# A change to a kernel

A Trainium2 kernel in raw Bass. Each change is traced through the code before it is run; then its result is given, and at the end why.

## The inputs

From the reference program:

~~~python
D_MODEL = 2048
BATCH = 1
SEQ = 256
DEPTH = 1
DEC_BATCH = 8
DEC_SEQ = 1
PAST_LEN = 1024
PAGE_SIZE = 128
N_HEADS = 8
HEAD_DIM = 64
V_DIM = 2 * HEAD_DIM
ATTN_QK = N_HEADS * 2 * HEAD_DIM
ATTN_WIDTH = N_HEADS * V_DIM
D_CONV = 1024
CONV_WIDTH = 3
D_FF = 5632
ROPE_THETA = 500000.0
ROT_DIM = HEAD_DIM // 4
Q_BLOCK = 128
LN_EPS = 1e-5
NEG_INF = -1e30
DEEPNORM_ALPHA = (2.0 * DEPTH) ** 0.25
DEEPNORM_BETA = (8.0 * DEPTH) ** -0.25
SPLIT_SIZES = (ATTN_QK, ATTN_QK, ATTN_WIDTH, D_CONV, D_CONV, D_CONV, D_MODEL, D_MODEL)
SPLIT_OFFSETS = [int(o) for o in np.cumsum(SPLIT_SIZES)[:-1]]
D_IN = int(sum(SPLIT_SIZES))
kernel_name = 'hybrid_diffattn_shortconv_macaron_deepnorm_step'
_drawn_inputs = setup_inputs
def setup_inputs(seed: int = 0) -> dict:
    key = jax.random.key(seed)
    ks = jax.random.split(key, 24)
    n_pages = PAST_LEN // PAGE_SIZE
    n_used = DEC_BATCH * n_pages
    n_pool = n_used + (n_used + 3) // 4
    def nrm(k, shape, scale):
        return jax.random.normal(k, shape, jnp.float32) * scale
    return {
        'x_prompt': nrm(ks[0], (BATCH, SEQ, D_MODEL), 1.0),
        'x_sample': nrm(ks[1], (DEC_BATCH, DEC_SEQ, D_MODEL), 1.0),
        'cache_k': nrm(ks[2], (DEPTH, n_pool, PAGE_SIZE, N_HEADS, V_DIM), 1.0),
        'cache_v': nrm(ks[3], (DEPTH, n_pool, PAGE_SIZE, N_HEADS, V_DIM), 1.0),
        'state_conv': nrm(ks[4], (DEPTH, DEC_BATCH, CONV_WIDTH - 1, D_CONV), 1.0),
        'page_table': jax.random.permutation(ks[5], n_pool)[:n_used].reshape(DEC_BATCH, n_pages).astype(jnp.int32),
        'ln_g': 1.0 + nrm(ks[6], (DEPTH, 3, D_MODEL), 0.02),
        'ln_b': nrm(ks[7], (DEPTH, 3, D_MODEL), 0.02),
        'ffn1_w_gate': nrm(ks[8], (DEPTH, D_MODEL, D_FF), D_MODEL ** -0.5),
        'ffn1_w_up': nrm(ks[9], (DEPTH, D_MODEL, D_FF), D_MODEL ** -0.5),
        'ffn1_w_down': nrm(ks[10], (DEPTH, D_FF, D_MODEL), D_FF ** -0.5 * DEEPNORM_BETA),
        'w_in': nrm(ks[11], (DEPTH, D_MODEL, D_IN), D_MODEL ** -0.5),
        'conv_w': nrm(ks[12], (DEPTH, CONV_WIDTH, D_CONV), CONV_WIDTH ** -0.5),
        'lambda_q1': nrm(ks[13], (DEPTH, HEAD_DIM), 0.1),
        'lambda_k1': nrm(ks[14], (DEPTH, HEAD_DIM), 0.1),
        'lambda_q2': nrm(ks[15], (DEPTH, HEAD_DIM), 0.1),
        'lambda_k2': nrm(ks[16], (DEPTH, HEAD_DIM), 0.1),
        'subln_g': 1.0 + nrm(ks[17], (DEPTH, V_DIM), 0.02),
        'w_attn_out': nrm(ks[18], (DEPTH, ATTN_WIDTH, D_MODEL), ATTN_WIDTH ** -0.5 * DEEPNORM_BETA),
        'w_conv_out': nrm(ks[19], (DEPTH, D_CONV, D_MODEL), D_CONV ** -0.5 * DEEPNORM_BETA),
        'w_o': nrm(ks[20], (DEPTH, D_MODEL, D_MODEL), D_MODEL ** -0.5 * DEEPNORM_BETA),
        'ffn2_w_gate': nrm(ks[21], (DEPTH, D_MODEL, D_FF), D_MODEL ** -0.5),
        'ffn2_w_up': nrm(ks[22], (DEPTH, D_MODEL, D_FF), D_MODEL ** -0.5),
        'ffn2_w_down': nrm(ks[23], (DEPTH, D_FF, D_MODEL), D_FF ** -0.5 * DEEPNORM_BETA),
    }
def setup_inputs(seed=0):
    import zlib
    import numpy as np
    out = dict(_drawn_inputs(seed))
    spreads = {}
    factors = {'lambda_q1': 7.841, 'lambda_k1': 8.0, 'lambda_q2': 7.725, 'lambda_k2': 8.0, 'subln_g': 8.0}
    for name, (base, spread) in spreads.items():
        noise = np.random.default_rng([zlib.crc32(name.encode()), seed]).standard_normal(out[name].shape)
        drawn = base * np.exp(spread * noise) if base else spread * noise
        out[name] = __import__('jax').numpy.asarray(drawn.astype(out[name].dtype))
    for name, factor in factors.items():
        out[name] = (out[name] * factor).astype(out[name].dtype)
    return out
~~~

## The kernel

This version passes the check below. Parts that the changes do not touch are left out, as marked.

~~~python
from contextlib import ExitStack, contextmanager
import numpy as np
import concourse.bass as bass
from concourse import mybir
ALU = mybir.AluOpType
ACT = mybir.ActivationFunctionType
F32 = mybir.dt.float32
F32R = mybir.dt.float32r
I32 = mybir.dt.int32
AX = mybir.AxisListType.X
P = 128
D = 2048
T = 256
B = 8
N = T + B
F = 5632
HEADS, HD, VD = 8, 64, 128
DC = 1024
PAGE, PAGES = 128, 8
DT, FT, AT = D // P, F // P, DC // P
KC, MC = 2, 4
RING = 4
LEAD = 3
WC = MC * P
# ... lines 25 to 28 left out
SCALE = HD ** -0.5
NEG = -1e30
ROT = 8
SLOTS = PAGES + 1
PT = 2
QUARTERS = 4
class Count:
    def __init__(self, n=0):
        self.n, self.term = n, 0
    def __call__(self, ahead=0):
        return self.term + (self.n + ahead)
    def add(self, by=1):
        self.n += by
        return self()
@contextmanager
def loop(eng, times, *steps):
    with eng.Fori(0, times) as i:
        starts = [c.n for c, _ in steps]
        for c, s in steps:
            c.term = i * s
        yield i
        for (c, s), n in zip(steps, starts):
            assert c.n == n + s, (c.n, n, s)
    for (c, s), n in zip(steps, starts):
        c.term, c.n = 0, n + times * s
# ... lines 54 to 56 left out
        self.landed = [Count() for _ in range(RING)]
        self.tiles = Count()
        self.chunks = Count(RING)
        self.out = [Count(MC), Count(MC)]
    def steps(self, chunks):
        return ((self.split, 2 * chunks), *((slot, 16 * 2 * chunks // RING) for slot in self.landed),
                (self.tiles, 2 * (MC - 1)), (self.chunks, 2 * chunks), (self.out[0], MC), (self.out[1], MC))
    def skip_panel(self, banks, chunks):
        self.tiles.add(MC - 1)
        self.chunks.add(chunks)
        self.out[banks].add(MC)
def program(nc, a, out):
    with ExitStack() as ctx:
        def sem(name):
            return ctx.enter_context(nc.semaphore(name))
        top = nc.sbuf_base
        end = nc.sbuf_usable_end
        def at(name, shape, dt=F32, offset=None):
            nonlocal top
            size = int(np.prod(shape[1:])) * 4
            if offset is None:
                top = -(-top // 32) * 32
                offset, top = top, top + size
            assert offset + size <= end, (name, offset, size, end)
            return nc.alloc_sbuf_tensor_at(name, shape, dt, offset=offset)
        TILE = N * 4
        x_at = (top + 31) // 32 * 32
        x_hi = at("x_hi", [P, DT, N], F32R)
        x_lo = at("x_lo", [P, DT, N], F32R)
# ... lines 86 to 90 left out
        ident = at("ident", [P, P])
        ones = at("ones", [P, P])
# ... lines 93 to 95 left out
        conv_w = at("conv_w", [P, 3, AT])
        conv_state = at("conv_state", [P, AT, B, 2])
        rope_cs = at("rope_cs", [P, 2, 3, ROT])
        subln = at("subln", [P, 1])
        lam_in = at("lam_in", [HD, 4])
        lam_prod = at("lam_prod", [HD, 2])
# ... lines 102 to 107 stand in the diff
        mean = at("mean", [P, N])
        mean_sq = at("mean_sq", [P, N])
        rstd = at("rstd", [P, N])
        eps = at("eps", [P, 2])
        warm = at("warm", [P, 1])
        area = (top + 31) // 32 * 32
# ... lines 114 to 116 left out
        top = area
        o_all = at("o_all", [P, HEADS, N])
        scores = at("scores", [P, B, SLOTS, 2 * HEADS])
        k_ring = at("k_ring", [P, 2, DC])
        qb_at = (top + 31) // 32 * 32
        q_bcast = at("q_bcast", [P, B, DC])
        m_hi = at("m_hi", [P, DT, N], F32R, qb_at)
        m_lo = at("m_lo", [P, DT, N], F32R, qb_at + DT * TILE)
        v_s = at("v_s", [B, DC])
        assert 2 * DT * TILE <= (B + 1) * DC * 4
# ... lines 127 to 155 stand in the diff
        o_sq = at("o_sq", [P, AT, N], F32, c_at + 2 * AT * TILE)
        kr_at = qb_at - 2 * DC * 4
        s_max = at("s_max", [P, P], F32, kr_at)
        s_diag = at("s_diag", [P, P], F32, kr_at + 512)
        s_rec = at("s_rec", [P, P], F32, kr_at + 1024)
        s_attn = at("s_attn", [P, B, SLOTS, HEADS], F32, kr_at + 1536)
# ... lines 162 to 166 left out
        ps = ctx.enter_context(nc.psum_tensor("ps", [P, 8, 512], F32))
# ... lines 168 to 177 left out
        out_of = [sem("out_of_banks0"), sem("out_of_banks1")]
# ... lines 179 to 183 left out
        lam_prod_ready = sem("lam_prod_ready")
        lam_sum = sem("lam_sum")
        lam_exp = sem("lam_exp")
# ... lines 187 to 195 left out
        ln_out = sem("ln_out")
        turned = sem("turned")
        tok_ready = sem("tok_ready")
        roped = sem("roped")
# ... lines 200 to 208 stand in the diff
        sc_max = sem("sc_max")
        sc_exp = sem("sc_exp")
        at_ready = sem("at_ready")
        at_turned = sem("at_turned")
        att_ready = sem("att_ready")
        pv_done = sem("pv_done")
        o_ready = sem("o_ready")
        conv_done = sem("conv_done")
        conv_new_ready = sem("conv_new_ready")
        conv_hi = sem("conv_hi")
        yc_ready = sem("yc_ready")
# ... lines 220 to 242 left out
        kv_stored = sem("kv_stored")
        conv_stored = sem("conv_stored")
        y_stored = sem("y_stored")
        q_scratch = nc.dram_tensor("q_scratch", [B, DC], F32, kind="Internal").ap()
        block = ctx.enter_context(nc.Block())
        K_CH, H_CH, A_CH = DT // KC, FT // KC, AT // KC
        FFN_PAIRS = F // WC
        OUT_PAIRS = D // WC // 2
        C_PAIRS = 3 * DC // (2 * WC)
# ... lines 252 to 257 stand in the diff
            n = Count()
            pages = Count()
            def chunk(w, k0, col):
                sp.wait_ge(w_lo_ready, n.add())
                s = (n.n - 1) % RING
                src = w[k0 * P:(k0 + KC) * P, bass.ds(col, WC)].rearrange("(k p) n -> p k n", p=P)
                sp.dma_start(w_raw[:, s], src).then_inc(w_landed[s], 16)
# ... lines 265 to 280 left out
            def page(cache, p, dst):
                return sp.dma_start(dst, cache[0, bass.ds(p, 1)].rearrange("a k h e -> (a k) (h e)"))
            def w_in_pair(i, seq=None):
                ids = None if seq is None else page_numbers(seq)
                for p in range(2):
                    for c in range(K_CH):
                        chunk(a["w_in"][0], KC * c, i * (2 * WC) + p * WC)
                        if seq is not None and c % 2 == 1:
                            j = (p * K_CH + c) // 2
                            sp.wait_ge(k_free, pages.add())
                            page(a["cache_k"], ids[j], k_ring[:, j % 2]).then_inc(k_landed[j % 2], 16)
            ffn(a["ffn1_w_gate"][0], a["ffn1_w_up"][0], a["ffn1_w_down"][0])
# ... lines 293 to 303 stand in the diff
                ids = page_numbers(b)
                for j in range(PAGES):
                    sp.wait_ge(w_lo_ready, n.add())
                    s = (n.n - 1) % RING
                    page(a["cache_v"], ids[j], w_raw[:, s].rearrange("p k n -> p (k n)")).then_inc(w_landed[s], 16)
# ... lines 309 to 323 left out
        def _(pool):
            nc.gpsimd.memset(ones[:], 1.0).then_inc(made, 1)
            nc.gpsimd.memset(ident[:], 0.0).then_inc(made, 1)
# ... lines 327 to 330 left out
            nc.gpsimd.affine_select(out=ident[:], in_=ident[:], compare_op=ALU.not_equal, fill=1.0, base=0,
                                    pattern=[[-1, P]], channel_multiplier=1).then_inc(made, 1)
            for j in (0, 2):
                nc.gpsimd.affine_select(out=mask[:, j], in_=mask[:, j], compare_op=ALU.is_ge, fill=NEG, base=0,
                                        pattern=[[-1, P]], channel_multiplier=1).then_inc(made, 1)
            pool.dma_start(page_ids[:], a["page_table"]).then_inc(page_ids_in, 16)
# ... lines 337 to 342 stand in the diff
            uses = [Count(), Count()]
            def panel(banks, hi, lo, chunks, after=None, ready=None):
                for c in range(chunks):
                    if after is not None and c > 0:
                        after(c - 1)
                    pe.wait_ge(w_lo_ready, n.add() + RING)
                    s = (n.n - 1) % RING
                    if ready is not None:
                        pe.wait_ge(x_ready, ready + c + 1)
                    for m in range(MC):
                        acc = ps[:, 4 * banks + m, 0:N]
                        if c == 0:
                            pe.wait_ge(out_of[banks], uses[banks].add())
                        for k in range(KC):
                            kt = c * KC + k
                            wh, wl = w_hi[:, s, k, m * P:(m + 1) * P], w_lo[:, s, k, m * P:(m + 1) * P]
                            nc.tensor.matmul(acc, wh, hi[:, kt], start=(kt == 0), stop=False)
                            nc.tensor.matmul(acc, wh, lo[:, kt], start=False, stop=False)
                            mm = nc.tensor.matmul(acc, wl, hi[:, kt], start=False, stop=(kt == chunks * KC - 1))
                        if m == MC - 1:
                            mm.then_inc(w_used, 1)
                        elif c == chunks - 1:
                            mm.then_inc(tile_done, 1)
                if after is not None:
                    after(chunks - 1)
            def pairs(times, hi, lo, chunks, ready=None):
                with loop(pe, times, (n, 2 * chunks), (uses[0], MC), (uses[1], MC)):
                    for banks in range(2):
                        panel(banks, hi, lo, chunks, ready=ready if banks == 0 else None)
            def pair(hi, lo, chunks, ready=None):
                for banks in range(2):
                    panel(banks, hi, lo, chunks, ready=ready if banks == 0 else None)
# ... lines 375 to 383 left out
            def out_and_norm(k, hi, lo, chunks):
# ... lines 385 to 395 left out
                panel(1, hi, lo, chunks, after=most_tiles)
                for m in range(MC):
                    pe.wait_ge(out_of[1], uses[1](m + 1))
                    mm = all_features(0, y[:, DT - MC + m], False, m == MC - 1)
                mm.then_inc(ln_sums, 1)
                for m in range(MC):
# ... lines 402 to 418 stand in the diff
            for banks in range(2):
                pe.sem_inc(out_of[banks], MC)
            pe.wait_ge(made, MADE)
# ... lines 422 to 473 stand in the diff
            pe.wait_ge(ss_max1, 1)
            nc.tensor.transpose(ps[:, 7, 0:P], s_max[:], ident[:]).then_inc(ss_turned, 1)
            panel(0, yc_hi, yc_lo, A_CH)
            pe.wait_ge(ss_diag, 1)
            nc.tensor.matmul(ps[:, 7, 0:P], ones[:], s_diag[:], start=True, stop=True).then_inc(ss_bcast, 1)
# ... lines 479 to 481 left out
            pe.wait_ge(out_of[0], uses[0](MC))
            nc.tensor.matmul(ps[:, 0, 0:P], ones[:], s_max[:], start=True, stop=True).then_inc(ss_den, 1)
# ... lines 484 to 486 left out
            def page_values(b):
# ... lines 488 to 494 left out
                for j in range(PAGES):
                    pe.wait_ge(w_lo_ready, n.add() + RING)
                    s = (n.n - 1) % RING
                    for w in (w_hi, w_lo):
                        for c in range(KC):
                            mm = nc.tensor.matmul(ps[0:2 * HEADS, rest + c], s_weights[:, b, j].rearrange("p c h -> p (c h)"),
# ... lines 501 to 535 left out
        def _(sc):
# ... lines 537 to 539 left out
            def split_hi(times):
                for _ in range(times):
                    s = n.n % RING
                    sc.wait_ge(w_used, n(1))
                    sc.wait_ge(w_landed[s], at_.landed[s].add(16))
                    n.add()
                    nc.scalar.activation(w_hi[:, s], w_raw[:, s], ACT.Copy).then_inc(w_hi_ready, 1)
            def take_out(banks, chunks, func, dst):
                at_.chunks.add(chunks)
                for m in range(MC):
                    if m < MC - 1:
                        sc.wait_ge(tile_done, at_.tiles.add())
                    else:
                        sc.wait_ge(w_used, at_.chunks())
                    nc.scalar.activation(dst(m), ps[:, 4 * banks + m, 0:N], func).then_inc(out_of[banks], 1)
                    out_n[banks].add()
# ... lines 556 to 573 left out
            def out_and_norm(k, chunks):
# ... lines 575 to 590 left out
                nc.scalar.activation(rstd[:], mean_sq[:], ACT.Sqrt, bias=eps[:, 0:1]).then_inc(ln_std, 1)
                for i in range(DT // KC):
                    sc.wait_ge(ln_scaled, (k - 1) * DT // KC + i + 1)
                    for t in range(KC * i, KC * (i + 1)):
                        g, b = ln_g[:, k - 1, t:t + 1], ln_b[:, k - 1, t:t + 1]
                        ins = nc.scalar.activation(y_norm[:, t], y[:, t], ACT.Identity, bias=b, scale=g)
                        if k < NORMS:
                            ins = nc.scalar.activation(x_hi[:, t], y[:, t], ACT.Identity, bias=b, scale=g)
                    ins.then_inc(ln_out, 1)
            def z_pair(tile, func=ACT.Copy):
                for banks in range(2):
# ... lines 602 to 618 stand in the diff
            for i, q in enumerate(quarters):
                sc.dma_start(y_norm[:, q, 0:T], x_prompt[:, q]).then_inc(x_in[i], 16)
                if i == 0:
                    sc.dma_start(y_norm[:, :, T:N], a["x_sample_t"].rearrange("(t p) n -> p t n", p=P)).then_inc(xs_in, 16)
            for i, q in enumerate(quarters):
# ... lines 624 to 626 left out
                nc.scalar.activation(x_hi[:, q], y_norm[:, q], ACT.Copy).then_inc(x_hi_ready, 1)
                if i < LEAD:
                    split_hi(1)
            sc.wait_ge(made, MADE)
# ... lines 631 to 688 stand in the diff
            split_hi(A_CH)
            sc.wait_ge(ss_attn, 1)
            nc.scalar.activation(s_weights[:, :, :, 0], s_attn[:, :, 0:PAGES], ACT.Copy).then_inc(pv_weights_hi, 1)
            at_.chunks.add(2 * A_CH)
            for b in range(B):
                split_hi(PAGES + (0 if b == 0 else 1))
                sc.wait_ge(w_used, at_.chunks.add(1 + PAGES))
                if b > 0:
                    sc.wait_ge(seq_turned, b)
                bank = 4 if b < B // 2 else 0
# ... lines 699 to 707 left out
            nc.scalar.activation(sq[:, 0:2048], ps[:, 4:8].rearrange("p b n -> p (b n)"), ACT.Sqrt,
                                 bias=eps[:, 1:2], scale=1.0 / VD).then_inc(o_std, 1)
            nc.scalar.activation(sq[:, 2048:], ps[:, 0, 0:AT * N - 2048], ACT.Sqrt,
                                 bias=eps[:, 1:2], scale=1.0 / VD).then_inc(o_std, 1)
# ... lines 712 to 723 left out
        def _(v):
# ... lines 725 to 729 left out
            def then(ins):
                ins.then_inc(dve_step, 1)
                v.wait_ge(dve_step, own.add())
            def split_lo(times, page=None):
                for _ in range(times):
                    s = n.n % RING
                    v.wait_ge(w_hi_ready, n.add())
                    at_.landed[s].add(16)
                    V.tensor_tensor(w_lo[:, s], w_raw[:, s], w_hi[:, s].bitcast(F32), ALU.subtract).then_inc(w_lo_ready, 1)
                    if page is not None and n.n % 2 == 0:
                        page()
# ... lines 741 to 814 left out
            def ffn(norm):
                with loop(v, FFN_PAIRS, *at_.steps(K_CH), (panels_h, 1)) as i:
                    split_lo(2 * K_CH - 1)
                    at_.skip_panel(0, K_CH)
                    for m in range(MC):
                        v.wait_ge(out_of[0], out_n[0](m + 1 - MC))
                        wait_tile(m, K_CH)
                        V.tensor_tensor(hid[:, m], hid[:, m], ps[:, MC + m, 0:N], ALU.mult).then_inc(out_of[1], 1)
                    out_n[1].add(MC)
                    split_lo(1)
                    v.wait_ge(h_hi_ready, panels_h.add())
                    V.tensor_tensor(h_lo[:, bass.ds(i * MC, MC)], hid[:],
                                    h_hi[:, bass.ds(i * MC, MC)].bitcast(F32), ALU.subtract).then_inc(h_ready, 1)
                out_and_norm(norm, H_CH, 0.5 / ALPHA)
            def z_pair(page=None):
# ... lines 830 to 847 stand in the diff
                for rows, j0, j1 in ((P, 0, PT), (B, PT, PT + 1)):
                    w = j1 - j0
                    x = qk_tok[0:rows, j0:j1].rearrange("p j (g d) -> p j g d", d=HD)
                    x1, x2 = x[:, :, :, 0:ROT], x[:, :, :, ROT:2 * ROT]
                    cos, sin = (rope_cs[0:rows, f, j0:j1].rearrange("p j (a r) -> p j a r", a=1)
                                .broadcast_to([rows, w, 16, ROT]) for f in range(2))
# ... lines 854 to 859 left out
                    ins = V.tensor_tensor(x2, t[2], t[3], ALU.add)
# ... lines 861 to 875 left out
            for c in range(2):
                V.tensor_tensor(lam_prod[:, c:c + 1], lam_in[:, 2 * c:2 * c + 1], lam_in[:, 2 * c + 1:2 * c + 2],
                                ALU.mult).then_inc(lam_prod_ready, 1)
            V.tensor_scalar(neg_eye[:], ident[0:B, 0:B], -NEG, NEG, ALU.mult, ALU.add)
            then(V.tensor_scalar(subln[:], subln[:], 1.0 - LAMBDA_INIT, None, ALU.mult))
            ffn(norm=1)
# ... lines 882 to 898 stand in the diff
            then(V.tensor_reduce(s_tmp[:, 0], q_s[:].rearrange("p (g d) -> p g d", d=HD), AX, ALU.add))
            new = scores[0:B, :, PAGES]
            then(V.tensor_tensor(new, s_tmp[:, 0:1].broadcast_to([B, B, 16]),
# ... lines 902 to 970 stand in the diff
                v.wait_ge(out_of[banks], out_n[banks]())
            def conv_gated(banks, t0, chunks):
                for m in range(MC):
                    wait_tile(m, chunks)
                    g = sig[:, 1, t0 + m]
                    V.tensor_tensor(g, g, ps[:, 4 * banks + m, 0:N], ALU.mult).then_inc(out_of[banks], 1)
                    out_n[banks].add()
            v.wait_ge(k_free, 2 + B * PAGES)
            V.tensor_reduce(s_max[:].rearrange("p (b c) -> p b c", b=B), scores[:].rearrange("p b s c -> p b c s"),
                            AX, ALU.max).then_inc(ss_max1, 1)
# ... lines 981 to 1092 left out
~~~

## The check

Each version is built for the chip and then run in the instruction-level simulator with its race detector on. The run must end, and the outputs must be finite and agree with the reference within bounds. A version can fail by a data race, a semaphore race, a deadlock, NaN or inf, wrong values, a read of memory that it has not written, or a refusal by the build. The simulator fills memory that was never written with NaN and refuses most reads of bytes that still belong to an earlier tile.

## Change 1, to the kernel above

~~~diff
--- before.py
+++ after.py
@@ -102,6 +102,7 @@
         lam = at("lam", [P, 4])
         page_ids = at("page_ids", [1, B * PAGES], I32)
         neg_eye = at("neg_eye", [B, B])
+        ln_at = (top + 31) // 32 * 32
         one_sum = at("one_sum", [P, N])
         sq_sum = at("sq_sum", [P, N])
         shift = at("shift", [P, N])
@@ -127,29 +128,27 @@
         early = (top + 31) // 32 * 32
         z_q = at("z_q", [P, AT, N])
         z_k = at("z_k", [P, AT, N])
-        zv_at = (top + 31) // 32 * 32
+        v_tok = at("v_tok", [P, PT, DC])
         z_v = at("z_v", [P, AT, N])
-        qk_tok = at("qk_tok", [P, 3, DC])
-        v_tok = at("v_tok", [P, PT, DC])
-        q_s = at("q_s", [B, DC])
-        rope_at = (top + 31) // 32 * 32
-        rope_t = at("rope_t", [P, 4, PT, 2 * HEADS, ROT])
-        stats = at("stats", [P, 2, 16])
+        zv_at = early + 2 * AT * TILE + PT * DC * 4
+        prob = at("prob", [P, 2, 3, P], F32, zv_at)
+        attn = at("attn", [P, 3, P], F32, zv_at + 3072)
+        attn_t = at("attn_t", [P, 3, P], F32, zv_at + 4608)
+        top = early
+        sig = at("sig", [P, 2, DT, N])
+        assert zv_at + AT * TILE <= top
+        c_at = top
+        z_c = at("z_c", [P, 3, AT, N])
+        q_s = at("q_s", [B, DC], F32, c_at)
+        rope_t = at("rope_t", [P, 4, PT, 2 * HEADS, ROT], F32, c_at + 4096)
+        qk_tok = at("qk_tok", [P, 3, DC], F32, c_at + AT * TILE)
+        stats = at("stats", [P, 16])
         s_tmp = at("s_tmp", [B, 2, 2 * HEADS])
-        prob = at("prob", [P, 2, 2, 3, P], F32, zv_at)
-        attn = at("attn", [P, 3, P], F32, zv_at + 6144)
-        attn_t = at("attn_t", [P, 3, P], F32, rope_at)
-        top = early
-        c_at = early
-        z_c = at("z_c", [P, 3, AT, N])
-        sig = at("sig", [P, 2, DT, N])
-        sig_at = early + 3 * AT * TILE
-        u_pad = at("u_pad", [P, AT, 2 + T], F32, sig_at)
-        u_s = at("u_s", [P, AT, B], F32, sig_at + 9216)
-        conv_o = at("conv_o", [P, AT, N], F32, sig_at + 10240)
-        conv_t = at("conv_t", [P, 3, AT, B], F32, sig_at + 19456)
-        conv_new = at("conv_new", [P, AT, B, 2], F32, sig_at + 20480)
-        yc_hi = at("yc_hi", [P, AT, N], F32R, c_at + AT * TILE)
+        u = z_c[:, 2]
+        conv_o = z_c[:, 1]
+        conv_t = at("conv_t", [P, 3, AT, B], F32, ln_at)
+        conv_new = at("conv_new", [P, AT, B, 2], F32, ln_at + 768)
+        yc_hi = at("yc_hi", [P, AT, N], F32R, c_at)
         yc_lo = at("yc_lo", [P, AT, N], F32R, c_at + 2 * AT * TILE)
         o_hi = at("o_hi", [P, AT, N], F32R, c_at)
         o_lo = at("o_lo", [P, AT, N], F32R, c_at + AT * TILE)
@@ -200,9 +199,11 @@
         q_kept = sem("q_kept")
         back = sem("back")
         back_ready = sem("back_ready")
+        new_scored = sem("new_scored")
         q_stored = sem("q_stored")
         qb_landed = sem("qb_landed")
         k_landed = [sem("k_landed0"), sem("k_landed1")]
+        k_mult = sem("k_mult")
         k_free = sem("k_free")
         sc_done = sem("sc_done")
         sc_masked = sem("sc_masked")
@@ -252,6 +253,10 @@
         G_PAIRS = 2 * D // (2 * WC)
         CONSTS, MADE = 16 * 7, 8
         NORM_AFTER = 3, 5
+        V_TURN, K_BACK, FIRST_HEAD, HEAD_CH = 1, 5, 7, 5
+        def at_head(h):
+            return FIRST_HEAD + HEAD_CH * h
+        assert at_head(HEADS) <= 2 * C_PAIRS * K_CH - 1
         assert KC * WC == DC and A_CH == B // 2
         @block.sync
         def _(sp):
@@ -293,11 +298,6 @@
             w_in_pair(0)
             sp.wait_ge(page_ids_in, 16)
             w_in_pair(1)
-            sp.wait_ge(q_kept, 1)
-            sp.dma_start(q_scratch, q_s[:]).then_inc(q_stored, 16)
-            sp.wait_ge(q_stored, 16)
-            for b in range(B):
-                sp.dma_start(q_bcast[:, b], q_scratch[b:b + 1].broadcast_to([P, DC])).then_inc(qb_landed, 16)
             with loop(sp, B, (n, 2 * K_CH), (pages, PAGES)) as i:
                 w_in_pair(i + 2, i)
             def v_pages(b):
@@ -337,6 +337,16 @@
             for dst, src in ((ln_g, "ln_g"), (ln_b, "ln_b"), (conv_w, "conv_w"), (conv_state, "state_conv"),
                              (rope_cs, "rope"), (subln, "subln_g"), (lam_in, "lambdas")):
                 pool.dma_start(dst[:], a[src]).then_inc(const_in, 16)
+            pool.wait_ge(q_kept, 1)
+            pool.dma_start(q_scratch, q_s[:]).then_inc(q_stored, 16)
+            pool.wait_ge(q_stored, 16)
+            for b in range(B):
+                pool.dma_start(q_bcast[:, b], q_scratch[b:b + 1].broadcast_to([P, DC])).then_inc(qb_landed, 16)
+            pool.wait_ge(qb_landed, 16 * B)
+            for page in range(B * PAGES):
+                pool.wait_ge(k_landed[page % 2], 16 * (page // 2 + 1))
+                keys = k_ring[:, page % 2]
+                nc.gpsimd.tensor_tensor(keys, keys, q_bcast[:, page // PAGES], ALU.mult).then_inc(k_mult, 1)
         @block.tensor
         def _(pe):
             n = Count()
@@ -402,17 +412,17 @@
                     pe.wait_ge(ln_squared, 6 * k - MC + m + 1)
                     mm = all_features(1, y_norm[:, DT - MC + m], False, m == MC - 1)
                 mm.then_inc(ln_sums, 1)
-            def to_tokens(z):
-                for j in range(3):
-                    for t in range(AT):
-                        w = P if j < PT else B
-                        mm = nc.tensor.transpose(ps[0:w, 2 * j + t // 4, (t % 4) * P:(t % 4 + 1) * P],
-                                                 z[:, t, j * P:j * P + w], ident[:])
+            def to_tokens(z, j):
+                w = P if j < PT else B
+                bank = 4 + 2 * j if j < PT else (0 if z is z_v else 2)
+                for t in range(AT):
+                    mm = nc.tensor.transpose(ps[0:w, bank + t // 4, (t % 4) * P:(t % 4 + 1) * P],
+                                             z[:, t, j * P:j * P + w], ident[:])
                 mm.then_inc(turned, 1)
             def from_tokens():
                 for h in range(HEADS):
                     for j in range(PT):
-                        mm = nc.tensor.transpose(ps[:, h // 2, (h % 2) * T + j * P:(h % 2) * T + (j + 1) * P],
+                        mm = nc.tensor.transpose(ps[:, 4 + h // 2, (h % 2) * T + j * P:(h % 2) * T + (j + 1) * P],
                                                  qk_tok[:, j, h * VD:(h + 1) * VD], ident[:])
                 mm.then_inc(back, 1)
             pe.sem_inc(w_used, RING)
@@ -422,52 +432,72 @@
             ffn(1, 0, 1)
             pair(x_hi, x_lo, K_CH, ready=DT // KC)
             banks_free()
-            to_tokens(z_q)
-            pe.wait_ge(lam_prod_ready, 2)
-            nc.tensor.matmul(ps[:, 7, 0:2], ones[0:HD, :], lam_prod[:], start=True, stop=True).then_inc(lam_sum, 1)
-            pe.wait_ge(roped, 1)
-            from_tokens()
-            pe.wait_ge(back_ready, 1)
-            pairs(2, x_hi, x_lo, K_CH)
+            for j in (2, 0, 1):
+                to_tokens(z_q, j)
+            pe.wait_ge(tok_ready, 1)
+            def q_back(c):
+                if c == 3:
+                    pe.wait_ge(roped, 1)
+                    from_tokens()
+                if c == 5:
+                    pe.wait_ge(back_ready, 1)
+                    pe.wait_ge(lam_prod_ready, 2)
+                    nc.tensor.matmul(ps[:, 7, 0:2], ones[0:HD, :], lam_prod[:], start=True, stop=True).then_inc(lam_sum, 1)
+            panel(0, x_hi, x_lo, K_CH, after=q_back)
+            pe.wait_ge(lam_exp, 1)
+            panel(1, x_hi, x_lo, K_CH)
+            pair(x_hi, x_lo, K_CH)
             banks_free()
-            to_tokens(z_k)
-            pe.wait_ge(tok_ready, 6)
-            pe.wait_ge(roped, 2)
-            from_tokens()
-            pe.wait_ge(back_ready, 2)
-            to_tokens(z_v)
-            pe.wait_ge(tok_ready, 9)
+            to_tokens(z_k, 2)
+            to_tokens(z_v, 2)
+            to_tokens(z_k, 0)
+            to_tokens(z_k, 1)
+            pe.wait_ge(tok_ready, 5)
             def prompt_scores(h):
-                if h >= 2:
-                    pe.wait_ge(sc_masked, 2 * (h - 1))
+                if h == 0:
+                    pe.wait_ge(back_ready, 2)
+                else:
+                    pe.wait_ge(sc_masked, 2 * h)
                 for c in range(2):
                     q, k = z_q[c * HD:(c + 1) * HD, h], z_k[c * HD:(c + 1) * HD, h]
-                    bank = 2 * (h % 2) + c
-                    nc.tensor.matmul(ps[:, bank, 0:P], q[:, 0:P], k[:, 0:P], start=True, stop=True)
-                    mm = nc.tensor.matmul(ps[:, bank, P:3 * P], q[:, P:T], k[:, 0:T], start=True, stop=True)
+                    nc.tensor.matmul(ps[:, 4 + c, 0:P], q[:, 0:P], k[:, 0:P], start=True, stop=True)
+                    mm = nc.tensor.matmul(ps[:, 4 + c, P:3 * P], q[:, P:T], k[:, 0:T], start=True, stop=True)
                 mm.then_inc(sc_done, 1)
-            def prompt_values(h):
+            def turn_attention(h):
                 pe.wait_ge(at_ready, h + 1)
                 if h >= 1:
                     pe.wait_ge(att_ready, h)
                 for b in range(3):
-                    mm = nc.tensor.transpose(ps[:, 4, b * P:(b + 1) * P], attn[:, b], ident[:])
+                    mm = nc.tensor.transpose(ps[:, 6, b * P:(b + 1) * P], attn[:, b], ident[:])
                 mm.then_inc(at_turned, 1)
+            def prompt_values(h):
                 pe.wait_ge(att_ready, h + 1)
                 if h >= 1:
                     pe.wait_ge(o_ready, h)
                 v = v_tok[:, :, h * VD:(h + 1) * VD]
-                nc.tensor.matmul(ps[:, 5, 0:P], v[:, 0], attn_t[:, 0], start=True, stop=True)
-                nc.tensor.matmul(ps[:, 5, P:T], v[:, 0], attn_t[:, 1], start=True, stop=False)
-                nc.tensor.matmul(ps[:, 5, P:T], v[:, 1], attn_t[:, 2], start=False, stop=True).then_inc(pv_done, 1)
-            prompt_scores(0)
-            prompt_scores(1)
-            for h in range(HEADS):
-                prompt_values(h)
-                if h + 2 < HEADS:
-                    prompt_scores(h + 2)
+                nc.tensor.matmul(ps[:, 7, 0:P], v[:, 0], attn_t[:, 0], start=True, stop=True)
+                nc.tensor.matmul(ps[:, 7, P:T], v[:, 0], attn_t[:, 1], start=True, stop=False)
+                nc.tensor.matmul(ps[:, 7, P:T], v[:, 1], attn_t[:, 2], start=False, stop=True).then_inc(pv_done, 1)
+            for p in range(2 * C_PAIRS):
+                def attention(c):
+                    x = p * K_CH + c
+                    if x == V_TURN:
+                        pe.wait_ge(tok_ready, 7)
+                        to_tokens(z_v, 0)
+                        to_tokens(z_v, 1)
+                    if x == K_BACK:
+                        pe.wait_ge(tok_ready, 9)
+                        pe.wait_ge(roped, 2)
+                        from_tokens()
+                    for h in range(HEADS):
+                        if x == at_head(h) + HEAD_CH:
+                            prompt_values(h)
+                        if x == at_head(h) + HEAD_CH - 1:
+                            turn_attention(h)
+                        if x == at_head(h):
+                            prompt_scores(h)
+                panel(0, x_hi, x_lo, K_CH, after=attention)
             pe.wait_ge(o_ready, HEADS)
-            pairs(C_PAIRS, x_hi, x_lo, K_CH)
             pairs(G_PAIRS, x_hi, x_lo, K_CH)
             pe.wait_ge(yc_ready, 1)
             banks_free()
@@ -602,17 +632,15 @@
                     split_hi(K_CH - 1)
                     take_out(banks, K_CH, func, lambda m: tile(MC * banks + m))
                     split_hi(1)
-            def tokens(*dst):
+            def tokens(dst, j, bank):
                 k = tokens.n = tokens.n + 1
                 sc.wait_ge(turned, k)
-                for j, d in enumerate(dst):
-                    w = P if j < PT else B
-                    src = ps[0:w, 2 * j:2 * j + 2].rearrange("p b n -> p (b n)")
-                    nc.scalar.activation(d, src, ACT.Copy).then_inc(tok_ready, 1)
+                w = P if j < PT else B
+                nc.scalar.activation(dst, ps[0:w, bank:bank + 2].rearrange("p b n -> p (b n)"), ACT.Copy).then_inc(tok_ready, 1)
             tokens.n = 0
             def turned_back(k, z):
                 sc.wait_ge(back, k)
-                nc.scalar.activation(z[:, :, 0:T], ps[:, 0:4].rearrange("p b (h t) -> p (b h) t", h=2),
+                nc.scalar.activation(z[:, :, 0:T], ps[:, 4:8].rearrange("p b (h t) -> p (b h) t", h=2),
                                      ACT.Copy).then_inc(back_ready, 1)
             x_prompt = a["x_prompt_t"].rearrange("(t p) n -> p t n", p=P)
             quarters = [slice(i, i + DT // QUARTERS) for i in range(0, DT, DT // QUARTERS)]
@@ -631,58 +659,84 @@
             sc.wait_ge(const_in, CONSTS)
             ffn(norm=1)
             z_pair(lambda m: z_q[:, m])
-            tokens(qk_tok[:, 0], qk_tok[:, 1], qk_tok[0:B, 2])
+            tokens(qk_tok[0:B, 2], 2, 2)
+            tokens(qk_tok[:, 0], 0, 4)
+            tokens(qk_tok[:, 1], 1, 6)
+            split_hi(4)
+            turned_back(1, z_q)
+            split_hi(2)
             sc.wait_ge(lam_sum, 1)
             nc.scalar.activation(lam[:, 0:2], ps[:, 7, 0:2], ACT.Exp).then_inc(lam_exp, 1)
-            turned_back(1, z_q)
-            z_pair(lambda m: z_k[:, m])
+            split_hi(K_CH - 1 - 6)
+            take_out(0, K_CH, ACT.Copy, lambda m: z_k[:, m])
+            split_hi(K_CH)
+            take_out(1, K_CH, ACT.Copy, lambda m: z_k[:, MC + m])
+            split_hi(1)
             z_pair(lambda m: z_v[:, m])
             sc.wait_ge(q_kept, 1)
-            tokens(qk_tok[:, 0], qk_tok[:, 1], qk_tok[0:B, 2])
-            turned_back(2, z_k)
-            tokens(v_tok[:, 0], v_tok[:, 1], v_s[:])
-            sc.wait_ge(tok_ready, 9)
-            for dst, src in (("k_prompt", qk_tok[:, 0:PT]), ("v_prompt", v_tok[:])):
-                sc.dma_start(out[dst].rearrange("(j p) e -> p j e", p=P), src).then_inc(kv_stored, 16)
-            for dst, src in (("k_sample", qk_tok[0:B, 2]), ("v_sample", v_s[:])):
-                sc.dma_start(out[dst], src).then_inc(kv_stored, 16)
+            tokens(qk_tok[0:B, 2], 2, 2)
+            tokens(v_s[:], 2, 0)
+            tokens(qk_tok[:, 0], 0, 4)
+            tokens(qk_tok[:, 1], 1, 6)
             def prompt_exp(h):
                 sc.wait_ge(sc_max, h + 1)
-                s = h % 2
                 for c in range(2):
                     for j in range(2):
-                        blocks = prob[:, s, c, 0:1] if j == 0 else prob[:, s, c, 1:3]
+                        blocks = prob[:, c, 0:1] if j == 0 else prob[:, c, 1:3]
                         i = 2 * c + j
-                        nc.scalar.activation(blocks, blocks, ACT.Exp, bias=stats[:, s, 4 + i:5 + i],
-                                             accum_out=stats[:, s, 8 + i:9 + i]).then_inc(sc_exp, 1)
-            def prompt_out(h):
+                        nc.scalar.activation(blocks, blocks, ACT.Exp, bias=stats[:, 4 + i:5 + i],
+                                             accum_out=stats[:, 8 + i:9 + i]).then_inc(sc_exp, 1)
+            def attention_turned(h):
                 sc.wait_ge(at_turned, h + 1)
                 if h >= 1:
                     sc.wait_ge(pv_done, h)
-                nc.scalar.activation(attn_t[:], ps[:, 4, 0:3 * P].rearrange("p (b q) -> p b q", b=3),
+                nc.scalar.activation(attn_t[:], ps[:, 6, 0:3 * P].rearrange("p (b q) -> p b q", b=3),
                                      ACT.Copy).then_inc(att_ready, 1)
+            def prompt_out(h):
                 sc.wait_ge(pv_done, h + 1)
-                nc.scalar.activation(o_all[:, h, 0:T], ps[:, 5, 0:T], ACT.Copy).then_inc(o_ready, 1)
-            for h in range(HEADS):
-                prompt_exp(h)
-                if h >= 1:
-                    prompt_out(h - 1)
-            prompt_out(HEADS - 1)
+                nc.scalar.activation(o_all[:, h, 0:T], ps[:, 7, 0:T], ACT.Copy).then_inc(o_ready, 1)
             z_all = z_c[:].rearrange("p c t n -> p (c t) n")
+            for x in range(LEAD, 2 * C_PAIRS * K_CH + LEAD):
+                split_hi(1)
+                if x == V_TURN + LEAD:
+                    tokens(v_tok[:, 0], 0, 4)
+                    tokens(v_tok[:, 1], 1, 6)
+                if x == K_BACK + LEAD:
+                    turned_back(2, z_k)
+                    sc.wait_ge(tok_ready, 9)
+                    for dst, src in (("k_prompt", qk_tok[:, 0:PT]), ("v_prompt", v_tok[:])):
+                        sc.dma_start(out[dst].rearrange("(j p) e -> p j e", p=P), src).then_inc(kv_stored, 16)
+                    for dst, src in (("k_sample", qk_tok[0:B, 2]), ("v_sample", v_s[:])):
+                        sc.dma_start(out[dst], src).then_inc(kv_stored, 16)
+                for h in range(HEADS):
+                    if x == at_head(h) + HEAD_CH - 1 + LEAD:
+                        attention_turned(h)
+                    if x == at_head(h) + HEAD_CH + LEAD:
+                        prompt_out(h)
+                    if x == at_head(h) + RING:
+                        prompt_exp(h)
+                p, last = divmod(x - (LEAD - 1), K_CH)
+                if last == K_CH - 1:
+                    if p == 0:
+                        sc.wait_ge(new_scored, 1)
+                    if p == 2:
+                        sc.wait_ge(kv_stored, 16 * 4)
+                    take_out(0, K_CH, ACT.Copy, lambda m: z_all[:, MC * p + m])
             sig_all = sig[:].rearrange("p c t n -> p (c t) n")
-            sc.wait_ge(kv_stored, 16 * 4)
-            sc.wait_ge(sc_masked, 2 * HEADS)
-            with loop(sc, C_PAIRS, *at_.steps(K_CH)) as i:
-                z_pair(lambda m: z_all[:, bass.ds(i * 8 + m, 1)])
-            sc.wait_ge(conv_new_ready, 2)
-            sc.dma_start(out["conv_prompt_t"].rearrange("(t p) k -> p t k", p=P), u_pad[:, :, T:T + 2]).then_inc(conv_stored, 16)
+            sc.wait_ge(o_ready, HEADS)
+            split_hi(K_CH - 1)
+            take_out(0, K_CH, ACT.Sigmoid, lambda m: sig_all[:, m])
+            split_hi(1)
+            sc.wait_ge(conv_new_ready, 3)
+            sc.dma_start(out["conv_prompt_t"].rearrange("(t p) k -> p t k", p=P), u[:, :, T - 2:T]).then_inc(conv_stored, 16)
             sc.dma_start(out["conv_sample_t"].rearrange("(t p) b k -> p t b k", p=P), conv_new[:]).then_inc(conv_stored, 16)
+            split_hi(K_CH - 1)
+            take_out(1, K_CH, ACT.Sigmoid, lambda m: sig_all[:, MC + m])
+            split_hi(1)
             sc.wait_ge(conv_done, 1)
-            nc.scalar.activation(yc_hi[:], conv_o[:], ACT.Copy).then_inc(conv_hi, 1)
-            sc.wait_ge(yc_ready, 1)
-            sc.wait_ge(conv_stored, 16 * 2)
-            with loop(sc, G_PAIRS, *at_.steps(K_CH)) as i:
-                z_pair(lambda m: sig_all[:, bass.ds(i * 8 + m, 1)], ACT.Sigmoid)
+            nc.scalar.activation(yc_hi[:], conv_o, ACT.Copy).then_inc(conv_hi, 1)
+            with loop(sc, G_PAIRS - 1, *at_.steps(K_CH)) as i:
+                z_pair(lambda m: sig_all[:, bass.ds(i * 8 + (8 + m), 1)], ACT.Sigmoid)
             split_hi(A_CH)
             sc.wait_ge(ss_shift, 1)
             nc.scalar.activation(scores[:], scores[:], ACT.Exp, scale=SCALE).then_inc(ss_exp, 1)
@@ -830,18 +884,13 @@
                 split_lo(2 * K_CH, page)
                 at_.skip_panel(0, K_CH)
                 at_.skip_panel(1, K_CH)
-            k_in = [Count(), Count()]
             k_turn = Count()
             def page_scores(seq):
                 def one():
                     j = k_turn.n % PAGES
-                    k_turn.add()
-                    keys = k_ring[:, j % 2]
-                    v.wait_ge(k_landed[j % 2], k_in[j % 2].add(16))
-                    q = q_bcast[:, bass.ds(seq, 1)].rearrange("p a e -> p (a e)")
-                    then(V.tensor_tensor(keys, keys, q, ALU.mult))
+                    v.wait_ge(k_mult, k_turn.add())
                     dst = scores_flat[:, bass.ds(seq * (SLOTS * 16) + j * 16, 16)]
-                    V.tensor_reduce(dst, keys.rearrange("p (g d) -> p g d", d=HD), AX, ALU.add).then_inc(k_free, 1)
+                    V.tensor_reduce(dst, k_ring[:, j % 2].rearrange("p (g d) -> p g d", d=HD), AX, ALU.add).then_inc(k_free, 1)
                 return one
             scores_flat = scores[:].rearrange("p b s c -> p (b s c)")
             def rope():
@@ -882,17 +931,17 @@
             z_pair()
             v.wait_ge(tok_ready, 3)
             rope()
+            v.wait_ge(roped, 1)
+            V.tensor_copy(q_s[:], qk_tok[0:B, PT]).then_inc(q_kept, 1)
+            z_pair()
             v.wait_ge(lam_exp, 1)
             then(V.tensor_tensor(lam[:, 2:3], lam[:, 1:2], lam[:, 0:1], ALU.subtract))
             then(V.tensor_scalar(lam[:, 2:3], lam[:, 2:3], -LAMBDA_INIT, None, ALU.add))
-            v.wait_ge(roped, 1)
-            V.tensor_copy(q_s[:], qk_tok[0:B, PT]).then_inc(q_kept, 1)
-            z_pair()
-            v.wait_ge(qb_landed, 16 * B)
             z_pair(page_scores(0))
-            v.wait_ge(tok_ready, 6)
+            v.wait_ge(tok_ready, 7)
             rope()
             v.wait_ge(roped, 2)
+            split_lo(2, page_scores(1))
             v.wait_ge(q_stored, 16)
             then(V.tensor_tensor(q_s[:], q_s[:], qk_tok[0:B, PT], ALU.mult))
             V.memset(scores[:, :, PAGES], NEG)
@@ -902,69 +951,83 @@
                                  ident[0:B, 0:B].rearrange("p (b a) -> p b a", a=1).broadcast_to([B, B, 16]), ALU.mult))
             then(V.tensor_tensor(new, new,
                                  neg_eye[:].rearrange("p (b a) -> p b a", a=1).broadcast_to([B, B, 16]), ALU.add))
+            v.sem_inc(new_scored, 1)
             def prompt_max(h):
                 v.wait_ge(sc_done, h + 1)
-                s = h % 2
+                if h >= 1:
+                    v.wait_ge(at_ready, h)
                 for c in range(2):
-                    V.scalar_tensor_tensor(prob[:, s, c].rearrange("p b k -> p (b k)"), ps[:, 2 * s + c, 0:3 * P], SCALE,
+                    V.scalar_tensor_tensor(prob[:, c].rearrange("p b k -> p (b k)"), ps[:, 4 + c, 0:3 * P], SCALE,
                                            mask[:].rearrange("p b k -> p (b k)"), ALU.mult, ALU.add).then_inc(sc_masked, 1)
                 v.wait_ge(sc_masked, 2 * (h + 1))
                 for c in range(2):
-                    V.tensor_reduce(stats[:, s, 2 * c:2 * c + 1], prob[:, s, c, 0], AX, ALU.max)
-                    ins = V.tensor_reduce(stats[:, s, 2 * c + 1:2 * c + 2],
-                                          prob[:, s, c, 1:3].rearrange("p b k -> p (b k)"), AX, ALU.max)
+                    V.tensor_reduce(stats[:, 2 * c:2 * c + 1], prob[:, c, 0], AX, ALU.max)
+                    ins = V.tensor_reduce(stats[:, 2 * c + 1:2 * c + 2],
+                                          prob[:, c, 1:3].rearrange("p b k -> p (b k)"), AX, ALU.max)
                 then(ins)
-                V.tensor_scalar(stats[:, s, 4:8], stats[:, s, 0:4], -1.0, None, ALU.mult).then_inc(sc_max, 1)
+                V.tensor_scalar(stats[:, 4:8], stats[:, 0:4], -1.0, None, ALU.mult).then_inc(sc_max, 1)
             def prompt_attn(h):
                 v.wait_ge(sc_exp, 4 * (h + 1))
-                s = h % 2
-                then(V.reciprocal(stats[:, s, 12:16], stats[:, s, 8:12]))
-                then(V.tensor_scalar(stats[:, s, 14:16], stats[:, s, 14:16], lam[:, 2:3], None, ALU.mult))
+                then(V.reciprocal(stats[:, 12:16], stats[:, 8:12]))
+                then(V.tensor_scalar(stats[:, 14:16], stats[:, 14:16], lam[:, 2:3], None, ALU.mult))
                 if h >= 1:
                     v.wait_ge(at_turned, h)
                 parts = ((0, slice(0, 1)), (1, slice(1, 3)))
                 for j, b in parts:
-                    ins = V.tensor_scalar(attn[:, b], prob[:, s, 0, b], stats[:, s, 12 + j:13 + j], None, ALU.mult)
+                    ins = V.tensor_scalar(attn[:, b], prob[:, 0, b], stats[:, 12 + j:13 + j], None, ALU.mult)
                 then(ins)
                 for j, b in parts:
                     ins = V.scalar_tensor_tensor(attn[:, b].rearrange("p b k -> p (b k)"),
-                                                 prob[:, s, 1, b].rearrange("p b k -> p (b k)"),
-                                                 stats[:, s, 14 + j:15 + j],
+                                                 prob[:, 1, b].rearrange("p b k -> p (b k)"),
+                                                 stats[:, 14 + j:15 + j],
                                                  attn[:, b].rearrange("p b k -> p (b k)"), ALU.mult, ALU.add)
                 ins.then_inc(at_ready, 1)
-            for h in range(HEADS):
-                prompt_max(h)
-                if h >= 1:
-                    prompt_attn(h - 1)
-            prompt_attn(HEADS - 1)
-            with loop(v, C_PAIRS, *at_.steps(K_CH), (k_in[0], 64), (k_in[1], 64), (k_turn, PAGES), (own, PAGES)) as i:
-                z_pair(page_scores(i + 1))
-            for banks in range(2):
-                v.wait_ge(out_of[banks], out_n[banks]())
-            V.memset(u_pad[:, :, 0:2], 0.0)
-            V.tensor_tensor(u_pad[:, :, 2:2 + T], z_c[:, 1, :, 0:T], z_c[:, 2, :, 0:T], ALU.mult)
-            then(V.tensor_tensor(u_s[:], z_c[:, 1, :, T:N], z_c[:, 2, :, T:N], ALU.mult))
+            chunks_c = 2 * C_PAIRS * K_CH
+            for x in range(LEAD + 2, chunks_c + LEAD):
+                split_lo(1)
+                for h in range(HEADS):
+                    if x == at_head(h) + RING:
+                        prompt_max(h)
+                    if x == at_head(h) + RING + 2:
+                        prompt_attn(h)
+                if x % 2 == 1 and k_turn.n < (1 + C_PAIRS) * PAGES:
+                    page_scores(1 + (k_turn.n - PAGES) // PAGES)()
+            at_.chunks.add(chunks_c)
+            at_.tiles.add(2 * C_PAIRS * (MC - 1))
+            out_n[0].add(2 * C_PAIRS * MC)
+            page = page_scores(1 + C_PAIRS)
+            v.wait_ge(out_of[0], out_n[0]())
+            then(V.tensor_tensor(u, z_c[:, 2], z_c[:, 1], ALU.mult))
+            v.sem_inc(conv_new_ready, 1)
+            split_lo(2, page)
             V.tensor_copy(conv_new[:, :, :, 0], conv_state[:, :, :, 1]).then_inc(conv_new_ready, 1)
-            V.tensor_copy(conv_new[:, :, :, 1], u_s[:]).then_inc(conv_new_ready, 1)
-            taps = [conv_state[:, :, :, 0], conv_state[:, :, :, 1], u_s[:]]
+            V.tensor_copy(conv_new[:, :, :, 1], u[:, :, T:N]).then_inc(conv_new_ready, 1)
+            taps = [conv_state[:, :, :, 0], conv_state[:, :, :, 1], u[:, :, T:N]]
             for j in range(3):
                 ins = V.tensor_tensor(conv_t[:, j], taps[j],
                                       conv_w[:, j].rearrange("p (t a) -> p t a", a=1).broadcast_to([P, AT, B]), ALU.mult)
+            then(ins)
             for t in range(AT):
-                ins = V.tensor_scalar(conv_o[:, t, 0:T], u_pad[:, t, 0:T], conv_w[:, 0, t:t + 1], None, ALU.mult)
+                ins = V.tensor_scalar(conv_o[:, t, 0:T], u[:, t, 0:T], conv_w[:, 2, t:t + 1], None, ALU.mult)
             then(ins)
-            for j in (1, 2):
+            split_lo(2, page)
+            for back in (1, 2):
                 for t in range(AT):
-                    ins = V.scalar_tensor_tensor(conv_o[:, t, 0:T], u_pad[:, t, j:j + T], conv_w[:, j, t:t + 1],
-                                                 conv_o[:, t, 0:T], ALU.mult, ALU.add)
+                    ins = V.scalar_tensor_tensor(conv_o[:, t, back:T], u[:, t, 0:T - back], conv_w[:, 2 - back, t:t + 1],
+                                                 conv_o[:, t, back:T], ALU.mult, ALU.add)
                 then(ins)
+                split_lo(2, page)
             then(V.tensor_tensor(conv_t[:, 0], conv_t[:, 0], conv_t[:, 1], ALU.add))
             then(V.tensor_tensor(conv_o[:, :, T:N], conv_t[:, 0], conv_t[:, 2], ALU.add))
-            V.tensor_tensor(conv_o[:], conv_o[:], z_c[:, 0], ALU.mult).then_inc(conv_done, 1)
+            V.tensor_tensor(conv_o, conv_o, z_c[:, 0], ALU.mult).then_inc(conv_done, 1)
+            split_lo(2 * K_CH - 8, page)
+            at_.skip_panel(0, K_CH)
+            at_.skip_panel(1, K_CH)
             v.wait_ge(conv_hi, 1)
-            V.tensor_tensor(yc_lo[:], conv_o[:], yc_hi[:].bitcast(F32), ALU.subtract).then_inc(yc_ready, 1)
-            with loop(v, G_PAIRS, *at_.steps(K_CH), (k_in[0], 64), (k_in[1], 64), (k_turn, PAGES), (own, PAGES)) as i:
-                z_pair(page_scores(i + (1 + C_PAIRS)))
+            v.wait_ge(conv_stored, 16 * 2)
+            V.tensor_tensor(yc_lo[:], conv_o, yc_hi[:].bitcast(F32), ALU.subtract).then_inc(yc_ready, 1)
+            with loop(v, G_PAIRS - 1, *at_.steps(K_CH), (k_turn, PAGES)) as i:
+                z_pair(page_scores(i + (2 + C_PAIRS)))
             def gate_tile(c, t):
                 return sig[:, c, bass.ds(t, 1)].rearrange("p a n -> p (a n)")
             for banks in range(2):
~~~

### Trace

1. Hunks in order.
- `ln_at` names the start of `one_sum`.
- `v_tok`, `z_v`, `prob`, `attn`, `attn_t`, `sig`, `z_c`, `q_s`, `rope_t`, `qk_tok`, `conv_*` and `yc_hi` move, and `stats` loses its two slots.
- Semaphores `new_scored` and `k_mult` are new, with constants `V_TURN`, `K_BACK`, `FIRST_HEAD`, `HEAD_CH`.
- SP loses the q DMAs. Pool takes them and the key products.
- PE: `to_tokens` works per block, turn-backs use banks 4-7, and attention is interleaved with the C panels on banks 0-3.
- ScalarE and VectorE are rescheduled to match. The convolution is unpadded and runs inside the first G pair.

2. Layout. TILE=1056, AT*TILE=8448. From `early`: z_q and z_k take 16896, v_tok runs to 25088, z_v to 33536. sig ends at 33792=c_at-early, so the assert holds. `prob`, `attn` and `attn_t` occupy zv_at+0..6144, inside z_v. From c_at: q_s 0..4096, rope_t to 8192, qk_tok 8448..20736, z_c to 25344.

3. Space. The old top was early+59136; the new one is early+25344+33792+64+128, so 59328, 192 more. Visible terms: x 33792, weights (if three 16384 rings) 49152, middle 58112, small tiles about 10560, tail 59328. The sum is 210944 against about 208 KiB usable per the Trainium skill's SBUF page. `sbuf_base` and some lines are left out, but the printed terms fit.

4. Does z_c overwrite live data? Panel p is taken out at x=8p+9. p=0 (x=9) covers q_s and rope_t; `sc.wait_ge(new_scored, 1)` follows VectorE's last use of both, and VectorE waited `q_stored`. p=2 (x=25) covers qk_tok; `kv_stored` 64 and `back` 2 (x=8) precede it. Closed.

5. q phase. PE transposes j=2 to banks 2-3, j=0 to 4-5, j=1 to 6-7. `tok_ready` 1 frees banks 2-3 before panel 0. After chunk 3, `roped` 1 implies `tok_ready` 3, so banks 4-7 are free for `from_tokens`. After chunk 5, `back_ready` 1 guards bank 7 for the lambda product, and PE waits `lam_exp` before panel 1. ScalarE splits 3..6, turns back, splits 7 and 8 (chunk 4 used), then exp: no circular wait. Splits are 4+2+1+8+1=16, as the pair needs.

6. k and v turns. ScalarE order k2, vs, k0, k1 gives `turned` 4..7, the PE order. `tok_ready` 5 frees banks 2-3 and 0-1 before C panel 0. At x=1 PE waits 7 and turns v into 4-7; ScalarE copies at x=4, whose split needs only chunk 0. At x=5 PE waits 9 and `roped` 2, which VectorE reached before splitting chunk 3. ScalarE turns back at x=8, before the take-out at 9.

7. Can head scheduling deadlock? Head 0: scores after chunk 7; VectorE max at x=11; ScalarE exp at x=11 (needs chunk 7 used); VectorE attention at 13, needing hi 13, hence chunk 9 used. PE turns after chunk 11; ScalarE copies at 14, needing chunk 10 used. PE values after chunk 12; ScalarE out at 15, needing chunk 11. Middle head 3 starts at 22 with the same offsets. The take-out at x=25 waits for chunk 23; no PE callback through 22 needs a later ScalarE action. Last head: 42, exp 46, attention 48, copy 49 (before the take-out in that iteration), values after 47, out at 50. The range ends at 50. Closed.

8. Single slots. `prompt_max(h)` waits `at_ready` h before rewriting prob; attn waits `at_turned`; attn_t waits `pv_done`; bank 6 waits `att_ready`, bank 7 `o_ready`, banks 4-5 `sc_masked` 2h. Stats are safe because `prompt_attn` consumed `sc_exp` 4h. Prob over z_v: `sc_done` comes from a later matmul, and the TensorE page states matmuls complete in program order.

9. Key ring. Pool waits `k_landed[page%2]` at 16*(page//2+1), multiplies, increments `k_mult`. VectorE waits k_turn and frees; SP waits `k_free` before reloading. Counts: 8 in z_v, 1 in `split_lo(2, ...)`, 23 for odd x 5..49, giving 32, then 8 in the first G pair and 24 in the loop, 64. Sequence numbers come to 1..3, then 4, then 5..7. At x=49 page 31 was issued after chunk 47. Both operands are SBUF fp32, legal for GpSimd, and consecutive products use different slots with DMA-written inputs. q_bcast waits `qb_landed` 128. Is the dropped SP wait on `q_kept` needed for k_ring's old h data? Pair 2 loads require lo splits of pair 1, which follow PE use of z chunks, past ffn1. Closed.

10. Counters. VectorE C splits: 2+46=48; chunks +48, tiles +18, out 24, matching six bank-0 panels. ScalarE: 48. The `own` step is rightly gone from the loops, since `one` no longer calls `then`.

11. sig over z_q, z_k, v_tok, prob: ScalarE waits `o_ready` 8 and earlier `kv_stored`. `o_ready` 8 follows the last values matmul and every VectorE prob read. G panel 1 on banks 4-7 follows PE's `o_ready` wait, which also implies the last mask read.

12. Convolution. VectorE waits all 24 take-outs, forms u in z_c[2] with a completion wait, then conv_o in z_c[1], whose old contents are no longer needed. Weights 2, then 1 and 0 with `back` 1 and 2, equal the padded form; rows before `back` get no term, as zero padding gives. The sample part keeps its taps. `conv_new_ready` 3 covers u and both copies. yc_hi replaces z_c[0] after `conv_done`; yc_lo replaces u after `conv_stored` 32.

13. G deadlock? ScalarE's first take-out needs G chunk 7; VectorE splits 3,4 / 5,6 / 7,8 / 9,10 between conv stages, with hi up to 9 already made and hi 10 made after the take-out. The `conv_new_ready` 3 wait was met after chunk 4. Splits total 8+8=16. Closed.

14. conv_t and conv_new use 1280 bytes over one_sum and sq_sum, idle between norms; `conv_stored` is waited before yc_ready, which gates the later norm. o_hi now shares bytes with yc_hi instead of o_lo. Its writer is left out, but the page-value stage ends after the yc panels.

15. Ranking. No step leads to a fault. The riskiest new access is the take-out into z_c[0] over q_s and rope_t at x=9, closed by `sc.wait_ge(new_scored, 1)`; next is qk_tok, closed by `kv_stored`. Unseen placements and the narrow space leave some doubt. The forecast is that the version passes.

Verdict before the run: it passes the check (chance of passing: 77 in 100).

### Result

The version passed the check.

## Why change 1 passed

A near version deadlocked:

~~~text
DeadlockException: Deadlock detected!
simulate(): machine quiescent with 55 timeline(s) still parked — deadlock:
  core 0 I-13952: parked on SemWait { wait: SyncWait { sync_type: semaphore, id: 110, ant_name: Some("w_landed2"), wait_mode: sem_ge_imm, wait_value: Some(1280), wait_reg: None }, receive_overhead_ns: 8 }
  core 0 I-16032: parked on SemWait { wait: SyncWait { sync_type: semaphore, id: 112, ant_name: Some("w_hi_ready"), wait_mode: sem_ge_imm, wait_value: Some(319), wait_reg: None }, receive_overhead_ns: 7 }
[cut]
~~~

From that version to this one:

~~~diff
--- before.py
+++ after.py
@@ -344,11 +344,8 @@
                 pool.dma_start(q_bcast[:, b], q_scratch[b:b + 1].broadcast_to([P, DC])).then_inc(qb_landed, 16)
             pool.wait_ge(qb_landed, 16 * B)
-            landed = [Count(), Count()]
-            with loop(pool, B, (landed[0], 16 * PAGES // 2), (landed[1], 16 * PAGES // 2)) as seq:
-                q = q_bcast[:, bass.ds(seq, 1)].rearrange("p a e -> p (a e)")
-                for j in range(PAGES):
-                    pool.wait_ge(k_landed[j % 2], landed[j % 2].add(16))
-                    keys = k_ring[:, j % 2]
-                    nc.gpsimd.tensor_tensor(keys, keys, q, ALU.mult).then_inc(k_mult, 1)
+            for page in range(B * PAGES):
+                pool.wait_ge(k_landed[page % 2], 16 * (page // 2 + 1))
+                keys = k_ring[:, page % 2]
+                nc.gpsimd.tensor_tensor(keys, keys, q_bcast[:, page // PAGES], ALU.mult).then_inc(k_mult, 1)
         @block.tensor
         def _(pe):
@@ -945,5 +942,5 @@
             rope()
             v.wait_ge(roped, 2)
-            split_lo(2)
+            split_lo(2, page_scores(1))
             v.wait_ge(q_stored, 16)
             then(V.tensor_tensor(q_s[:], q_s[:], qk_tok[0:B, PT], ALU.mult))
@@ -994,11 +991,9 @@
                     if x == at_head(h) + RING + 2:
                         prompt_attn(h)
-                if x % 2 == 0:
+                if x % 2 == 1 and k_turn.n < (1 + C_PAIRS) * PAGES:
                     page_scores(1 + (k_turn.n - PAGES) // PAGES)()
             at_.chunks.add(chunks_c)
             at_.tiles.add(2 * C_PAIRS * (MC - 1))
             out_n[0].add(2 * C_PAIRS * MC)
-            while k_turn.n < (1 + C_PAIRS) * PAGES:
-                page_scores(1 + (k_turn.n - PAGES) // PAGES)()
             page = page_scores(1 + C_PAIRS)
             v.wait_ge(out_of[0], out_n[0]())
~~~

The easiest place to break is the key ring's place in SP's single queue. SP issues a chunk's load, then after each odd chunk waits on `k_free` for a page, and only then loads the next chunk. With the 2 initial credits implied by `v.wait_ge(k_free, 2 + B * PAGES)`, page 10, issued after C chunk 5, needs page 8 reduced. Page 8 must therefore be freed without chunk 6.

The passing code frees page 8 in `split_lo(2, page_scores(1))`, at chunk 3. It frees page 9 at chunk 5 through `x % 2 == 1`, and page k at chunk 2(k-8)+3. The load of page m, after chunk 2(m-8)+1, needs page m-2, freed at chunk 2(m-8)-1.

The near version used `split_lo(2)` and `x % 2 == 0`, so page 8 came after the low split of chunk 6. SP likely stood at page 10's `k_free` wait, ahead of chunk 6's load. The message fits. Before C come 264 ffn1 chunks and three pairs of 16, 312 in all. C chunk 6 is the 319th overall and the 80th in slot 2. That gives `w_landed2` 1280 for ScalarE and `w_hi_ready` 319 for VectorE. SP's own parked wait is in the cut part. The cyclic order is the code's.

On a chip. No chip run of this version is shown, and a pass in the simulator leaves that open.

The trace in hindsight. Step 9 decided it, but only in part. It counted all 64 pages and checked that page 31 is loaded before use. It never followed SP held on `k_free` before the next chunk's load, and the deadlock checks of steps 7 and 13 left that queue out.

Step 4 is false in "p=0 (x=9) covers q_s and rope_t": p=0 writes bytes 0 to 4224, so q_s and 128 bytes of rope_t, and p=1 writes the rest. Its "p=2 (x=25) covers qk_tok" is false too: p=2 writes 8448 to 12672, and p=3 and p=4 reach the rest. The waits still precede these writes.

Step 3 rested on left-out tiles and step 14 on an unseen writer. The pass settles that space suffices and that no race shows in the simulator.

To carry over. When one queue interleaves weight chunks with ring pages, check for each page wait that the consumer frees the needed slot before it requires any chunk queued behind that wait; equal totals do not show this.
